# A change to a kernel

A Trainium2 kernel in raw Bass. Each change is traced through the code before it is run; then its result is given, and at the end why.

## The inputs

From the reference program:

~~~python
D_MODEL = 1024
BATCH = 1
SEQ = 1024
DEPTH = 1
D_MIX = D_MODEL
RWKV_HEAD = 64
RWKV_HEADS = 8
RWKV_WIDTH = RWKV_HEADS * RWKV_HEAD
DECAY_LORA = 64
ICLR_LORA = 64
GATE_LORA = 128
MLA_HEADS = 8
MLA_NOPE = 64
MLA_ROPE = 32
MLA_V = 64
MLA_WIDTH = MLA_HEADS * MLA_V
Q_LORA = 384
KV_LORA = 256
ROPE_BASE = 10000.0
ATTN_BLOCK = 128
D_FF = 4 * D_MODEL
ALPHA = (2 * DEPTH) ** 0.25
BETA = (8 * DEPTH) ** -0.25
LN_EPS = 1e-5
RMS_EPS = 1e-6
GN_EPS = 64e-5
RWKV_SPLITS = [RWKV_WIDTH, RWKV_WIDTH, RWKV_WIDTH, DECAY_LORA, ICLR_LORA, GATE_LORA]
MLA_SPLITS = [Q_LORA, KV_LORA, MLA_ROPE]
RWKV_COLS = sum(RWKV_SPLITS)
MLA_COLS = sum(MLA_SPLITS)
IN_COLS = RWKV_COLS + MLA_COLS
kernel_name = "hymba_rwkv7_mla_deepnorm_layer"
_drawn_inputs = setup_inputs
def setup_inputs(seed: int = 0) -> dict:
    key = jax.random.key(seed)
    ks = jax.random.split(key, 26)
    f32 = jnp.float32
    nrm = lambda k, shape, s: jax.random.normal(k, shape, f32) * s
    L = DEPTH
    x = jax.random.normal(ks[0], (BATCH, SEQ, D_MODEL), f32)
    offset = jax.random.randint(ks[1], (BATCH, 1), 0, 4096, dtype=jnp.int32)
    positions = (offset + jnp.arange(SEQ, dtype=jnp.int32)[None, :]).astype(jnp.int32)
    return {
        "x": x,
        "positions": positions,
        "w_in": nrm(ks[2], (L, D_MODEL, IN_COLS), D_MODEL ** -0.5),
        "shift_mu": jax.random.uniform(ks[3], (L, RWKV_COLS), f32),
        "decay_w0": jax.random.uniform(ks[4], (L, RWKV_WIDTH), f32, -5.0, 1.0),
        "decay_w2": nrm(ks[5], (L, DECAY_LORA, RWKV_WIDTH), 0.1),
        "iclr_a0": nrm(ks[6], (L, RWKV_WIDTH), 0.5),
        "iclr_a2": nrm(ks[7], (L, ICLR_LORA, RWKV_WIDTH), 0.1),
        "gate_g2": nrm(ks[8], (L, GATE_LORA, RWKV_WIDTH), GATE_LORA ** -0.5),
        "k_k": 0.85 + nrm(ks[9], (L, RWKV_WIDTH), 0.05),
        "k_a": 1.0 + nrm(ks[10], (L, RWKV_WIDTH), 0.05),
        "r_k": nrm(ks[11], (L, RWKV_HEADS, RWKV_HEAD), 0.1),
        "lnx_g": 1.0 + nrm(ks[12], (L, RWKV_WIDTH), 0.1),
        "lnx_b": nrm(ks[13], (L, RWKV_WIDTH), 0.01),
        "q_norm_g": 1.0 + nrm(ks[14], (L, Q_LORA), 0.1),
        "w_uq": nrm(ks[15], (L, Q_LORA, MLA_HEADS * (MLA_NOPE + MLA_ROPE)), Q_LORA ** -0.5),
        "kv_norm_g": 1.0 + nrm(ks[16], (L, KV_LORA), 0.1),
        "w_ukv": nrm(ks[17], (L, KV_LORA, MLA_HEADS * (MLA_NOPE + MLA_V)), KV_LORA ** -0.5),
        "w_out": nrm(ks[18], (L, D_MIX, D_MODEL), BETA * D_MIX ** -0.5),
        "ln1_g": 1.0 + nrm(ks[19], (L, D_MODEL), 0.1),
        "ln1_b": nrm(ks[20], (L, D_MODEL), 0.01),
        "w_ffn1": nrm(ks[21], (L, D_MODEL, D_FF), D_MODEL ** -0.5),
        "w_ffn2": nrm(ks[22], (L, D_FF, D_MODEL), BETA * D_FF ** -0.5),
        "ln2_g": 1.0 + nrm(ks[23], (L, D_MODEL), 0.1),
        "ln2_b": nrm(ks[24], (L, D_MODEL), 0.01),
    }
def setup_inputs(seed=0):
    import zlib
    import numpy as np
    out = dict(_drawn_inputs(seed))
    spreads = {}
    factors = {'decay_w2': 5.632,
     'k_k': 61.592,
     'k_a': 17.667,
     'lnx_g': 8.275,
     'lnx_b': 64.0,
     'q_norm_g': 8.0,
     'kv_norm_g': 7.917,
     'ln1_b': 5.671,
     'ln2_b': 5.711}
    for name, (base, spread) in spreads.items():
        noise = np.random.default_rng([zlib.crc32(name.encode()), seed]).standard_normal(out[name].shape)
        drawn = base * np.exp(spread * noise) if base else spread * noise
        out[name] = __import__('jax').numpy.asarray(drawn.astype(out[name].dtype))
    for name, factor in factors.items():
        out[name] = (out[name] * factor).astype(out[name].dtype)
    return out
~~~

## The kernel

This version passes the check below. Parts that the changes do not touch are left out, as marked.

~~~python
from contextlib import ExitStack
import numpy as np
import concourse.bass as bass
from concourse import mybir
ALU = mybir.AluOpType
ACT = mybir.ActivationFunctionType
F32 = mybir.dt.float32
F32R = mybir.dt.float32r
I32 = mybir.dt.int32
AX_X = mybir.AxisListType.X
P = 128
D = 1024
S = 1024
KT = D // P
TT = S // P
HALF = 512
# ... lines 17 to 60 left out
    def wait(self, n=None):
# ... lines 62 to 73 left out
def sems(nc, ctx, *names):
    return [ctx.enter_context(nc.semaphore(n)) for n in names]
def project3(nc, outs, w_hi, w_lo, r_hi, r_lo, tiles):
    for kt in range(tiles):
        for n, (w, r) in enumerate(((w_hi, r_hi), (w_hi, r_lo), (w_lo, r_hi))):
# ... lines 79 to 96 left out
        last = nc.tensor.matmul(out[:, c, tt, :], square[:, tt * P:(tt + 1) * P], ones_block[:, 0:P:HD],
                                start=True, stop=True)
# ... lines 99 to 113 left out
def input_projection(nc, mem, k, t, x, w_in, positions):
    x_tok = mem.at("x_tok", 38 + 48, [P, TT, D])
    x_hi = mem.at("xT_hi", 118, [P, KT, S], F32R)
    x_lo = mem.at("xT_lo", 150, [P, KT, S], F32R)
    w_raw = [mem.at(f"win_raw{j}", 182 + 4 * j, [P, KT, P]) for j in range(2)]
    w_hi = [mem.at(f"win_hi{j}", 190 + 4 * j, [P, KT, P], F32R) for j in range(2)]
    w_lo = [mem.at(f"win_lo{j}", 198 + 4 * j, [P, KT, P], F32R) for j in range(2)]
    hT, cols, ident, ps = k.hT, k.cols, k.ident, k.ps
# ... lines 122 to 175 left out
    with ExitStack() as ctx:
        consts_in, cols_in, xT_ready, xhi_done, xlo_done, keep_done = sems(
# ... lines 178 to 180 left out
        w_split = sems(nc, ctx, "a_w_split0", "a_w_split1")
        w_whi = sems(nc, ctx, "a_w_hi0", "a_w_hi1")
        slab_mm = sems(nc, ctx, "a_slab_mm0", "a_slab_mm1")
# ... lines 184 to 203 left out
        def _(sp):
# ... lines 205 to 213 left out
            sp.dma_start(pos[:], positions.to_broadcast([P, S])).then_inc(pos_in, 16)
            def load(j, n):
                if n < TRIPS:
                    sp.wait_ge(w_split[j], n)
                    sp.dma_start(w_raw[j][:], w_in[2 * PAIR[n] + j]).then_inc(w_in_sem[j], 16)
            def slab_leaves(j, n):
                if n >= FIRST_ROT:
                    sp.wait_ge(h_mixed[j], n + 1)
                    slab = 2 * PAIR[n] + j
                    dst = k.r_d[:, slab - T_R, :] if slab < T_K else k.v_d[:, slab - T_V, :]
                    sp.dma_start(dst, rotating[j][:]).then_inc(slab_out[j], 16)
            def later_weights():
                sp.wait_ge(a_mm, RT)
                sp.wait_ge(decayed, 2 * RT)
                sp.wait_ge(cum_out, 16 * RT)
                sp.wait_ge(low_mm, RT - 1)
                sp.wait_ge(beta_out[0], 16 * RT // 2)
                for src, at, raw in ((t["w_uq"], slice(HD, HD + ROPE), k.w_rot[0]),
                                     (t["w_ukv"], slice(0, HD), k.w_key[0])):
                    heads = src[:, :, :, at].rearrange("h p c n -> p c h n")
                    for c in range(heads.shape[1]):
                        sp.dma_start(raw[:, c, :, :], heads[:, c, :, :]).then_inc(up_in, 16)
            load(0, 1)
            for n in range(TRIPS):
                c = n - FIRST_C
                if n:
                    slab_leaves(1, n - 1)
                load(1, n + 1)
                if n == 0:
                    sp.dma_start(w_lora[:], t["w_lora"]).then_inc(lora_in, 16)
                    sp.dma_start(chunk_mask[:], t["chunk_mask"]).then_inc(lora_in, 16)
                if 0 < c <= RT:
                    sp.wait_ge(keys_decayed, c)
                    sp.dma_start(k.kk_d[:, c - 1, :], all_of(kk)).then_inc(kk_out, 16)
                    sp.wait_ge(beta_ready, c)
                    sp.dma_start(k.beta_d[:, c - 1, :], all_of(beta[(c - 1) % 2])).then_inc(beta_out[(c - 1) % 2], 16)
                if 0 <= c < RT:
                    sp.wait_ge(cum_done, c + 1)
                    sp.dma_start(k.cum_d[:, c, :], all_of(cum)).then_inc(cum_out, 16)
                slab_leaves(0, n)
                load(0, n + 2)
                if n == FIRST_C:
                    sp.wait_ge(rotated, 1)
                    for j in range(4):
                        for i, part in enumerate((pe32, sw32)):
                            sp.dma_start(k.trig_d[i, 32 * j:32 * j + 32, :], trig[part, :]).then_inc(trig_out, 16)
                if n == TRIPS - 1:
                    later_weights()
                if 0 <= c < RT:
                    sp.wait_ge(blend_done, c + 1)
                    sp.dma_start(k.key_d[:, c, :], hT[:, T_K + c, :]).then_inc(key_out, 16)
                if 0 < c <= RT:
                    sp.wait_ge(low_ready, c)
                    for p in range(2):
                        sp.dma_start(matrices(k.low_d)[c - 1, :, p].rearrange("m r j -> r m j"), low[own[p], :, :])\
                            .then_inc(low_out, 16)
            sp.wait_ge(low_mm, RT)
            sp.wait_ge(beta_out[1], 16 * RT // 2)
            heads = t["w_ukv"][:, :, :, HD:P].rearrange("h p c n -> p c h n")
            for c in range(KVLT):
                sp.dma_start(k.w_val[0][:, c, :, :], heads[:, c, :, :]).then_inc(val_in, 16)
            slab_leaves(1, TRIPS - 1)
            for j in range(2):
                sp.wait_ge(slab_out[j], 16 * (TRIPS - FIRST_ROT))
                sp.wait_ge(beta_out[j], 16 * RT // 2)
            sp.wait_ge(kk_out, 16 * RT)
            sp.wait_ge(key_out, 16 * RT)
            sp.wait_ge(low_out, 32 * RT)
            sp.wait_ge(trig_out, 16 * 8)
        @block.tensor
        def _(pe):
            mm = nc.tensor.matmul
            pe.wait_ge(consts_in, 16)
            for g in range(2):
                for tt in range(4):
                    pe.wait_ge(x_in[4 * g + tt], 16)
                    for kt in range(KT):
                        if g and tt == 0:
                            pe.wait_ge(xlo_done, kt + 1)
                        last = nc.tensor.transpose(ps[:, kt, tt * P:(tt + 1) * P],
# ... lines 294 to 301 stand in the diff
                    if kt == at:
                        between()
                    for i, (w, r) in enumerate(((w_hi, x_hi), (w_hi, x_lo), (w_lo, x_hi))):
                        for b in range(2):
                            last = mm(ps[:, 2 * j + b, :], w[j][:, kt, :], r[:, kt, b * HALF:(b + 1) * HALF],
                                      start=kt == 0 and i == 0, stop=kt == KT - 1 and i == 2)
                last.then_inc(slab_mm[j], 1)
            def latent_sums():
                pe.wait_ge(init, 1)
                for n in range(2):
                    pe.wait_ge(summed, n + 1)
                    for b in range(2):
                        last = mm(ps[:, 4 + 2 * n + b, :], ones[:], square[:, n, b * HALF:(b + 1) * HALF],
                                  start=True, stop=True)
                    last.then_inc(sum_mm, 1)
            def key_sums(cs, j, n):
                def go():
                    pe.wait_ge(h_mixed[j], n)
                    pe.wait_ge(ones_in, 16)
                    for c in cs:
                        pe.wait_ge(keys_squared, c + 1)
                        head_stats(nc, sums(c), key_square[c], k.ones_block, c).then_inc(keys_summed, 1)
                return go
            def lora(c):
                if c == 0:
                    pe.wait_ge(lora_in, 32)
                    pe.wait_ge(tanh_done, 1)
                    pe.wait_ge(rooted, 2)
                if c >= 1:
                    pe.wait_ge(logw_done, c)
                    pe.wait_ge(rate_done, c)
                    pe.wait_ge(kk_done, c)
                if c >= 2:
                    pe.wait_ge(low_ready, c - 1)
                for i, (bank, done) in enumerate(((Z, z_mm), (A_, a_mm))):
                    for b in range(2):
                        last = mm(ps[:, bank + b, :], w_lora[:, i, c * P:(c + 1) * P],
                                  hT[:, T_WA, b * HALF:(b + 1) * HALF], start=True, stop=True)
                    last.then_inc(done, 1)
            def spread_norm(c):
                pe.wait_ge(rate_done, c + 1)
                pe.wait_ge(wide_done, c + 1)
                spread_stats(nc, [ps[:, W, :], ps[:, W + 1, :]], wide, ident).then_inc(spread, 1)
            def low_products(c):
                pe.wait_ge(logw_done, min(c + 2, RT))
                pe.wait_ge(keys_decayed, c + 1)
                pe.wait_ge(beta_ready, c + 1)
                for m in range(NC_):
                    for rows in own:
                        last = mm(flat(X)[rows, m * CH:(m + 1) * CH], beta[c % 2][rows, m, :], kk[rows, m, :],
                                  start=True, stop=True)
                last.then_inc(low_mm, 1)
            for n in range(TRIPS):
                c = n - FIRST_C
                if 0 <= c < RT:
# ... lines 357 to 363 stand in the diff
                if n == 3:
                    latent_sums()
                if 0 < c <= RT:
                    low_products(c - 1)
                if 0 <= c < RT:
                    spread_norm(c)
                if n == 6:
                    pe.wait_ge(keys_rooted, RT)
                if n in (4, 5):
                    slab(n, 1, 4, key_sums((n - 4,), 0, n + 1))
                else:
                    slab(n, 1)
            pe.wait_ge(latents_lo, QLT + KVLT)
            for done, (w, at, tiles) in enumerate(((k.w_rot, Z, range(QLT)), (k.w_key, A_, range(QLT, QLT + KVLT)))):
                pe.wait_ge(up_lo, done + 1)
                if at == Z:
                    pe.wait_ge(low_ready, RT)
                else:
                    pe.wait_ge(kk_done, RT)
                up_product(nc, (ps[:, at, :], ps[:, at + 1, :]), w, 0, k.lat_hi, k.lat_lo, tiles)
        @block.scalar
        def _(act):
            A = nc.scalar.activation
            for n in range(2 * KT):
                g, kt = divmod(n, KT)
                act.wait_ge(xT_ready, n + 1)
                A(x_hi[:, kt, g * HALF:(g + 1) * HALF], ps[:, kt, :], ACT.Copy).then_inc(xhi_done, 1)
            act.wait_ge(keep_done, 1)
            def evict(n, j):
                act.wait_ge(slab_mm[j], n + 1)
                if n > FIRST_ROT:
                    act.wait_ge(slab_out[j], 16 * (n - FIRST_ROT))
                slab = 2 * PAIR[n] + j
                A(place(n, j), flat(2 * j), ACT.Identity, scale=keep[:, slab:slab + 1]).then_inc(h_scaled[j], 1)
            def key_squares(c):
                act.wait_ge(h_mixed[c % 2], 5 + c // 2)
                if c == 1:
                    act.wait_ge(keys_summed, 1)
                if c == 2:
                    act.wait_ge(latents_lo, QLT + KVLT)
                A(key_square[c][:], hT[:, T_K + c, :], ACT.Square, scale=cols[:, C_KK + c:C_KK + c + 1])\
                    .then_inc(keys_squared, 1)
            def key_root(c):
                act.wait_ge(keys_summed, c + 1 if c < 2 else RT)
                A(norm[:, c, :, :], sums(c)[:, c, :, :], ACT.Sqrt).then_inc(keys_rooted, 1)
            def round_latents(cs):
                for c in cs:
                    act.wait_ge(normed, c + 1)
                    A(k.lat_hi[c][:], hT[:, T_CQ + c, :], ACT.Copy).then_inc(latents_hi, 1)
            def rates(c):
                act.wait_ge(z_mm, c + 1)
                if c == 0:
                    act.wait_ge(normed, QLT)
                    act.wait_ge(rotated, 1)
                if c == 1:
                    act.wait_ge(spread, 1)
                    act.wait_ge(keys_summed, 2)
                if c >= 2:
                    act.wait_ge(low_out, 32 * (c - 1))
                    act.wait_ge(beta_out[c % 2], 16 * (c // 2))
                A(all_of(logw), flat(Z), ACT.Sigmoid, bias=cols[:, C_W0 + c:C_W0 + c + 1]).then_inc(logw_done, 1)
                act.wait_ge(a_mm, c + 1)
                A(all_of(beta[c % 2]), flat(A_), ACT.Sigmoid, bias=cols[:, C_A0 + c:C_A0 + c + 1]).then_inc(rate_done, 1)
                act.wait_ge(rate_done, c + 1)
                if c:
                    act.wait_ge(beta_ready, c)
                A(rate[:], all_of(beta[c % 2]), ACT.Identity, scale=cols[:, C_KA + c:C_KA + c + 1],
                  bias=keep_a[:, c:c + 1]).then_inc(key_rate, 1)
            def decays(c):
                act.wait_ge(cum_done, c + 1)
                if c:
                    act.wait_ge(keys_decayed, c)
                A(decay[:], cum[:], ACT.Exp, scale=-EXP_M05).then_inc(decayed, 1)
            def undecays(c):
                act.wait_ge(blend_done, c + 1)
                A(undecay[:], cum[:], ACT.Exp, scale=EXP_M05).then_inc(decayed, 1)
            evict(0, 0)
            evict(0, 1)
            evict(1, 0)
            evict(1, 1)
# ... lines 444 to 500 left out
        def _(dve):
# ... lines 502 to 505 left out
            def split(j, n):
                if n < TRIPS:
                    dve.wait_ge(w_in_sem[j], 16 * (n + 1))
                    split2(nc, dve, w_raw[j][:], w_hi[j][:], w_lo[j][:], w_whi[j], n + 1, w_split[j])
# ... lines 510 to 624 left out
            for g in range(2):
                cut = slice(g * HALF, (g + 1) * HALF)
                for kt in range(KT):
                    dve.wait_ge(xhi_done, g * KT + kt + 1)
                    V.tensor_tensor(x_lo[:, kt, cut], ps[:, kt, :], x_hi[:, kt, cut].bitcast(F32), ALU.subtract)\
                        .then_inc(xlo_done, 1)
# ... lines 631 to 676 left out
def mla(nc, mem, k, t):
    input_projection(nc, mem, k, t, *k.layer_in)
    hT, ident, ones, ps = k.hT, k.ident, k.ones, k.ps
# ... lines 680 to 775 left out
    with ExitStack() as ctx:
# ... lines 777 to 886 left out
        def _(pe):
            mm = nc.tensor.matmul
            def left(name):
# ... lines 890 to 892 left out
                elif kind == "rot":
# ... lines 894 to 908 left out
            def values(i, banks):
                for b in range(2):
                    at = slice((2 * i + b) * P, (2 * i + b + 1) * P)
                    for c in range(KVLT):
                        for n, (r, w) in enumerate(((lat_hi, w_val[1]), (lat_lo, w_val[1]), (lat_hi, w_val[2]))):
                            last = mm(ps[:, banks[b], :], r[QLT + c][:, at],
# ... lines 915 to 936 left out
            def s_item(h, qt):
                z = h % SETS
                if qt == S_ORDER[0]:
# ... lines 940 to 942 left out
                    elif h:
                        rows_out(h)
                q = q_hi[z][0:96, qt * P:(qt + 1) * P]
                for n, b in enumerate(BANKS[qt]):
# ... lines 947 to 950 left out
                    last = mm(ps[:, b, 0:width], q, k_hi[z][0:96, keys], start=True, stop=not diag)
                    if diag:
                        last = mm(ps[:, b, width - P:width], causal_r[:], ident_r[:], start=False, stop=True)
                    last.then_inc(item[b], 1)
            def m_item(h):
                for b in range(2):
# ... lines 957 to 959 left out
                    for n in range(4):
                        last = mm(ps[0:1, b, n * P:(n + 1) * P], top_r[:, 4 * b + n:4 * b + n + 1], ident_r[:],
                                  start=True, stop=True)
                    last.then_inc(item[b], 1)
            def st(h, kt):
# ... lines 965 to 970 left out
                for b in range(2):
# ... lines 972 to 978 left out
                    for n, (kk, qq) in enumerate(((k_hi, q_hi), (k_hi, q_lo), (k_lo, q_hi))):
                        last = mm(out, kk[z][0:97, keys], qq[z][0:97, q], start=n == 0, stop=n == 2 and not diag)
                    if diag:
                        last = mm(out[:, 0:P], ident_r[:], causal_r[:], start=False, stop=True)
                last.then_inc(st_ready, 1)
            def pv(h, kt):
# ... lines 985 to 988 left out
                for b in range(2):
# ... lines 990 to 992 left out
                    last = mm(ps[:, O[b], lo - b * HALF:HALF], pair[:, 64 * (h % 2):64 * (h % 2) + P],
                              probs[kt % 3][:, lo:(b + 1) * HALF], start=kt == 0, stop=kt == (3, 7)[b])
                last.then_inc(pv_done, 1)
            def sweep(h, more):
                turns = LATE_TURNS if h + 1 in LATE else TURNS
                def turn(what):
# ... lines 999 to 1002 left out
                    elif what == "m":
# ... lines 1004 to 1262 left out
        last = nc.tensor.matmul(outs[tt // 4][:, at:at + P], wide[:, tt * P:(tt + 1) * P], ident[:], start=True, stop=True)
# ... lines 1264 to 1270 left out
def rwkv_chunks(nc, mem, k):
    ident, ps = k.ident, k.ps
# ... lines 1273 to 1310 left out
    with ExitStack() as ctx:
# ... lines 1312 to 1345 left out
        def _(pe):
            mm = nc.tensor.matmul
            def rhs_step(n):
# ... lines 1349 to 1354 left out
                for c in range(RT):
                    for p in range(2):
                        mm(ps[own[p], B_RY, cols(c)], ks[q][own[p], c, A_, :], v_tok[q][own[p], c, :],
                           start=True, stop=False)
                    for p in range(2):
                        last = mm(ps[own[p], B_RY, cols(c)], kk_all[own[p], c, now(n)], state[q][own[p], c, :],
                                  start=False, stop=True)
                last.then_inc(rhs_mm, 1)
            def sa_step(n):
                pe.wait_ge(rhs_ready, n + 1)
                pe.wait_ge(xt_up, n + 1)
                for c in range(RT):
                    for p in range(2):
                        last = mm(ps[own[p], B_SA, cols(c)], inv_t[n % 3][own[p], c, :], rhs[own[p], c, :],
                                  start=True, stop=True)
                last.then_inc(sa_mm, 1)
            def state_step(n):
# ... lines 1372 to 1374 left out
                for c in range(RT):
                    for p in range(2):
                        mm(ps[own[p], B_SA, cols(c)], bk_tok[q][own[p], K, c, :], v_tok[q][own[p], c, :],
                           start=True, stop=False)
                    for p in range(2):
                        last = mm(ps[own[p], B_SA, cols(c)], bk_tok[q][own[p], B, c, :], u[own[p], c, :],
                                  start=False, stop=True)
                last.then_inc(s_mm, 1)
            def y_step(n):
                q, a = n % 2, n % 3
                for c in range(RT):
                    for p in range(2):
                        mm(ps[own[p], B_RY, cols(Y0 + c)], state[q][own[p], c, :], rd[a][own[p], c, :],
                           start=True, stop=False)
                    for p in range(2):
                        mm(ps[own[p], B_RY, cols(Y0 + c)], v_tok[q][own[p], c, :], ks[q][own[p], c, R, :],
                           start=False, stop=False)
                    for p in range(2):
                        last = mm(ps[own[p], B_RY, cols(Y0 + c)], u[own[p], c, :], bs[q][own[p], c, :],
                                  start=False, stop=True)
                last.then_inc(y_mm, 1)
            def scores_step(m):
# ... lines 1397 to 1401 left out
                for c in range(RT):
                    for p in range(2):
                        mm(ps[own[p], B_KS, cols(2 * c + A_)], kd[q][own[p], c, :], kk_all[own[p], c, now(m)],
                           start=True, stop=True)
                    for p in range(2):
                        mm(ps[own[p], B_KS, cols(2 * c + R)], kd[q][own[p], c, :], rd[a][own[p], c, :],
                           start=True, stop=True)
                    for p in range(2):
                        last = mm(ps[own[p], B_B, cols(c)], beta[own[p], c, now(m)], rd[a][own[p], c, :],
                                  start=True, stop=True)
                last.then_inc(scores_mm, 1)
            def transposes(m):
# ... lines 1414 to 1419 left out
                for c in range(RT):
                    for p in range(2):
                        mm(ps[own[p], B_BKT, cols(B * RT + c)], beta[own[p], c, now(m)], k.eye[own[p], :],
                           start=True, stop=True)
                    for p in range(2):
                        mm(ps[own[p], B_BKT, cols(K * RT + c)], kd[q][own[p], c, :], k.eye[own[p], :],
# ... lines 1426 to 1430 left out
                for c in range(RT):
                    for p in range(2):
                        last = mm(ps[own[p], B_V, cols(c)], hT[own[p], T_V + c, now(m)], centre[own[p], :],
                                  start=True, stop=True)
                last.then_inc(tr_done, 1)
            def product(bank, lhsT, rhs_of, at=0):
                for c in range(RT):
                    for p in range(2):
                        last = mm(ps[own[p], bank, cols(at + c)], lhsT[own[p], c, :], rhs_of[own[p], c, :],
# ... lines 1440 to 1512 left out
        def _(dve):
# ... lines 1514 to 1553 left out
            def last_head_split(n):
# ... lines 1555 to 1558 left out
                elif n == 1:
# ... lines 1560 to 1607 left out
def mix_ffn(nc, mem, k, t, out):
    ps, x1, ident = k.ps, k.x1, k.ident
# ... lines 1610 to 1617 left out
    w_hi = mem.at("wout_hi", 126, [P, KT, D], F32R)
    w_lo = mem.at("wout_lo", 158, [P, KT, D], F32R)
# ... lines 1620 to 1628 left out
    x_hi, x_lo = k.x1T_hi, k.x1T_lo
# ... lines 1630 to 1642 left out
    MOVING = {
        "p1": (lambda kt: x_hi[:, kt, LO], lambda kt: x_lo[:, kt, LO]),
        "p2": (lambda kt: x_hi[:, HK + kt, LO], lambda kt: x_lo[:, HK + kt, LO]),
        "p3": (lambda kt: x_hi[:, HK + kt, HI], lambda kt: x_lo[:, HK + kt, HI]),
        "p4": (lambda kt: t_hi[4][:, kt, :], lambda kt: t_lo[4][:, kt, :]),
        "p5": (lambda kt: x_hi[:, kt, HI], lambda kt: x_lo[:, kt, HI]),
# ... lines 1649 to 1696 left out
    READ = {"p1": 1, "p6": 1, "p7": 2, "p5": 4, "p3": 5, "p2": 6, "p4": 7}
# ... lines 1698 to 1739 left out
    banks = lambda b, n: ps[:, b:b + n, :]
    with ExitStack() as ctx:
        x_in, rows_in, init, w_whi, w_split, mix_mm, mixed, var_done, sd_done, scaled, normed, last_normed = sems(
# ... lines 1743 to 1771 left out
        def _(sp):
# ... lines 1773 to 1775 left out
            for i in range(AHEAD, KT):
                sp.wait_ge(w_split, i - AHEAD + 1)
# ... lines 1778 to 1809 left out
            sp.wait_ge(w_split, KT)
# ... lines 1811 to 1884 left out
        def _(pe):
            def products(tt, kts):
                tok, bank = slice(tt * P, (tt + 1) * P), mix_bank(tt)
                for kt in kts:
                    y_hi, y_lo = y(kt)
                    for n, (a, w) in enumerate(((y_hi, w_hi), (y_hi, w_lo), (y_lo, w_hi))):
# ... lines 1891 to 1926 left out
            def early(i):
                pe.wait_ge(w_split, i + 1)
# ... lines 1929 to 1945 left out
            def plain(u, i, cut, kts):
                if cut == LO:
                    right = lambda kt: (x_hi[:, kt, LO], x_lo[:, kt, LO])
                else:
                    right = lambda kt: (t_hi[4][:, kt, :], t_lo[4][:, kt, :]) if kt < HK else (x_hi[:, kt, HI], x_lo[:, kt, HI])
# ... lines 1951 to 1989 left out
            for c in range(RT):
# ... lines 1991 to 1996 left out
                pe.wait_ge(w_split, 5 + c)
# ... lines 1998 to 2054 left out
            for u in range(PLAIN, NU):
                for name in ORDER:
# ... lines 2057 to 2059 left out
                    elif 4 <= n < 8:
                        pe.wait_ge(relu0, n + 1)
                    elif n >= 8:
# ... lines 2063 to 2096 left out
        def _(act):
# ... lines 2098 to 2105 left out
            def squares(h, c):
# ... lines 2107 to 2109 left out
                elif h:
                    act.wait_ge(spread, RT - 1 + c)
                A(square[c % 2][:], y_all[:, c, half[h]], ACT.Square).then_inc(sq_done, 1)
            def out_high(i):
                if i >= AHEAD:
                    act.wait_ge(w_in[i % AHEAD], 16 * (i // AHEAD))
                A(w_hi[:, W_ORDER[i], :], w_raw[i % AHEAD][:], COPY).then_inc(w_whi, 1)
# ... lines 2117 to 2165 left out
            for kt in range(KT):
                act.wait_ge(xlo_ready, kt + 1)
                A(xt_raw[:, kt, :], ps[:, kt % 4, :], COPY).then_inc(xraw_done, 1)
                A(x_hi[:, kt, LO], ps[:, kt % 4, :], COPY).then_inc(xlow_hi, 1)
# ... lines 2170 to 2173 left out
            def second_half(kt):
# ... lines 2175 to 2178 left out
                A(x_hi[:, HK + kt, HI], ps[:, b22_bank(kt), :], COPY).then_inc(b22_hi, 1)
            def high_t(n, kt):
                made = {1: t1_made, 2: t2_made, 3: t3_made, 4: t4_made}[n]
                src = {1: b12_raw[:, kt, :], 2: xt_raw[:, kt, :], 3: t3_raw[:, kt, :], 4: xt_raw[:, HK + kt, :]}[n]
                dst = x_hi[:, kt, HI] if n == 1 else t_hi[n][:, kt, :]
# ... lines 2184 to 2266 left out
        def _(dve):
# ... lines 2268 to 2278 left out
            def out_low(i):
                dve.wait_ge(w_whi, i + 1)
                V.tensor_tensor(w_lo[:, W_ORDER[i], :], w_raw[i % AHEAD][:], w_hi[:, W_ORDER[i], :].bitcast(F32), ALU.subtract)\
                    .then_inc(w_split, 1)
# ... lines 2283 to 2356 left out
            for tt in range(2, TT):
                if tt == TT - 1:
                    for kt in range(KT):
                        dve.wait_ge(xraw_done, kt + 1)
                        dve.wait_ge(xlow_hi, kt + 1)
                        V.tensor_tensor(x_lo[:, kt, LO], xt_raw[:, kt, :], x_hi[:, kt, LO].bitcast(F32), ALU.subtract)\
# ... lines 2363 to 2380 left out
            def second_half(kt):
# ... lines 2382 to 2385 left out
                V.tensor_tensor(x_lo[:, HK + kt, HI], ps[:, b22_bank(kt), :], x_hi[:, HK + kt, HI].bitcast(F32), ALU.subtract)\
                    .then_inc(b22_lo, 1)
                V.tensor_tensor(t3_raw[:, kt, :], ps[:, b22_bank(kt), :], b12_raw[:, kt, :], ALU.subtract).then_inc(t3_made, 1)
            def low_t(n, kt):
                src = {1: b12_raw[:, kt, :], 2: xt_raw[:, kt, :], 3: t3_raw[:, kt, :], 4: xt_raw[:, HK + kt, :]}[n]
                hi, lo = (x_hi[:, kt, HI], x_lo[:, kt, HI]) if n == 1 else (t_hi[n][:, kt, :], t_lo[n][:, kt, :])
# ... lines 2392 to 2471 left out
            def read(i):
# ... lines 2473 to 2479 left out
                elif i == 3:
# ... lines 2481 to 2484 left out
                elif i == 4:
# ... lines 2486 to 2543 left out
        def _(pool):
            G = nc.gpsimd
            step = k.pool_steps.on(pool)
            def sums(u):
# ... lines 2548 to 2551 left out
                elif u == 3:
# ... lines 2553 to 2671 left out
        k.ps = ctx.enter_context(nc.psum_tensor("banks", [P, 8, HALF], F32))
# ... lines 2673 to 2680 left out
def lay_out(i):
# ... lines 2682 to 2685 left out
    last = np.concatenate([np.zeros((D, HD), np.float32), pe, pe[:, swap]], axis=1)
# ... lines 2687 to 2705 left out
    merge = np.stack([m for mm in merge for m in (mm, mm.T)], axis=1).astype(np.int32)
# ... lines 2707 to 2730 left out
~~~

## The check

Each version is built for the chip and then run in the instruction-level simulator with its race detector on. The run must end, and the outputs must be finite and agree with the reference within bounds. A version can fail by a data race, a semaphore race, a deadlock, NaN or inf, wrong values, a read of memory that it has not written, or a refusal by the build. The simulator fills memory that was never written with NaN and refuses most reads of bytes that still belong to an earlier tile.

## Change 1, to the kernel above

~~~diff
--- before.py
+++ after.py
@@ -294,8 +294,15 @@
                                                    x_tok[:, 4 * g + tt, kt * P:(kt + 1) * P], ident[:])
                         if tt == 3:
                             last.then_inc(xT_ready, 1)
-            pe.wait_ge(xlo_done, 2 * KT)
-            pe.wait_ge(xhi_done, 2 * KT)
+            def first_slab():
+                pe.wait_ge(w_split[0], 1)
+                for b in range(2):
+                    for kt in range(KT):
+                        pe.wait_ge(xlo_done, KT + max(kt * b + 1, b + 1))
+                        for i, (w, r) in enumerate(((w_hi, x_hi), (w_hi, x_lo), (w_lo, x_hi))):
+                            last = mm(ps[:, b, :], w[0][:, kt, :], r[:, kt, b * HALF:(b + 1) * HALF],
+                                      start=kt == 0 and i == 0, stop=kt == KT - 1 and i == 2)
+                last.then_inc(slab_mm[0], 1)
             def slab(n, j, at=None, between=None):
                 pe.wait_ge(w_split[j], n + 1)
                 for kt in range(KT):
@@ -357,7 +364,9 @@
                     lora(c)
                 if n in (5, 6):
                     pe.wait_ge(keys_rooted, n - 4)
-                if n == 6:
+                if n == 0:
+                    first_slab()
+                elif n == 6:
                     slab(n, 0, 5, key_sums((2, 3), 1, 6))
                 else:
                     slab(n, 0)
~~~

### Trace

1. The diff, in order.
   - Hunk 1 deletes the PE waits `pe.wait_ge(xlo_done, 2 * KT)` and `pe.wait_ge(xhi_done, 2 * KT)` that stood after the transposes.
   - Hunk 1 adds `first_slab()`. It waits on `w_split[0]` and on `xlo_done` per `(b, kt)`, runs 2 × 8 × 3 matmuls into PSUM banks 0 and 1 from `w_hi[0]`, `w_lo[0]`, `x_hi`, `x_lo`, and increments `slab_mm[0]` once.
   - Hunk 2 calls `first_slab()` at trip 0 in place of `slab(0, 0)`. The `n == 6` and default branches stay.

2. What `xlo_done` counts. DVE runs `for g in range(2)`, `for kt in range(KT)`: `dve.wait_ge(xhi_done, g * KT + kt + 1)`, then a subtract that reads `ps[:, kt, :]` and `x_hi[:, kt, cut]`, writes `x_lo[:, kt, cut]` and increments `xlo_done`. With KT = 8, values 1 to 8 cover the columns 0:512 of kt = 0..7, and values 9 to 16 cover the columns 512:1024 of kt = 0..7. One instruction on one engine supplies each increment. The value 8 + m therefore means that the first half is complete and that the second half is complete for kt = 0..m-1.

3. The new thresholds, `KT + max(kt * b + 1, b + 1)`.
   - b = 0: `max(1, 1)` for every kt, so 9 each time.
   - b = 1: kt = 0 gives max(1, 2) = 2, so 10; kt = 1 gives 10; kt = 2 gives 11; kt = 4 gives 13; kt = 7 gives 16.
   - The largest value is 16 = 2 × KT, which the DVE loop reaches.

4. Is the moving operand written before each read? For b = 0 the reads are `r[:, kt, 0:512]`, all covered by 8, and the wait is 9. For b = 1 the reads are `r[:, kt, 512:1024]`, which need 8 + kt + 1: 9 for kt = 0 (wait 10), 10 for kt = 1 (wait 10), 13 for kt = 4 (wait 13), 16 for kt = 7 (wait 16). Every read is covered.

5. Does losing the `xhi_done` wait leave ACT's writes of `x_hi` unordered with PE? ACT writes `x_hi[:, kt, ...]` with `.then_inc(xhi_done, 1)`. DVE waits for that count before the subtract that increments `xlo_done`, and PE waits on `xlo_done`. The chain ACT to DVE to PE holds for each kt. The increments sit on the producing engine instructions, which the Trainium skill's PSUM page says fire on completion. The removed wait was implied by the chain.

6. Is bank 0 free when matmul b = 0, kt = 0 opens it with `start=True`? In group g = 1 the transposes put tokens 512:1024 of kt = 0 in bank 0. Its readers are ACT's `A(x_hi[:, kt, ...], ps[:, kt, :])` at n = 8 and DVE's subtract at g = 1, kt = 0. The latter produces `xlo_done` = 9, and ACT's read precedes it through `xhi_done` = 9. PE waits for 9, so both reads are finished. The PE transposes come earlier on the PE queue, and the TensorE page states that matmuls start and complete in program order.

7. Is bank 1 free at b = 1, kt = 0? Its second-group readers finish with `xlo_done` = 10. The plain index would give only 9 there, and `b + 1` raises it to 10. That is exactly the count needed, so this edge closes too.

8. Can a bank conflict arise while the other banks are still being read? During b = 0, PE writes only bank 0 while ACT and DVE may still read banks 1 to 7. During b = 1, PE writes only bank 1 while they may read banks 2 to 7. The PSUM page says that two engines collide only on the same bank and quadrant. No pair coincides.

9. Is there an SBUF overlap between PE's early reads and the writes still running? In b = 0, PE reads the columns 0:512 of `x_hi` and `x_lo`, while ACT and DVE write the columns 512:1024. In b = 1, PE reads at kt what is already complete, while the others write later kt. The bytes are disjoint in each case.

10. Accumulation. Per bank, `start` is set at kt = 0, i = 0 only, and `stop` at kt = 7, i = 2. Each bank holds 24 matmuls of one group covering 512 fp32 columns, which is one 2 KiB bank. Bank 0's group finishes before bank 1's opens, and clearing one bank leaves the other alone. The three products are the same triples as in `slab`, so the sums match apart from nothing: the order of kt and i within a bank is unchanged.

11. The count on `slab_mm[0]`. The old `slab(0, 0)` incremented it once after its last matmul, and `first_slab` also does so once, after b = 1, kt = 7, i = 2. ACT's `evict(0, 0)` waits for `slab_mm[0]` ≥ 1 and reads `flat(0)`, the two banks. Matmuls complete in program order, so bank 0 is finished as well. Later counts n + 1 stay aligned.

12. Weights. `pe.wait_ge(w_split[0], 1)` equals the old `w_split[j], n + 1` at j = 0, n = 0. The operands `w[0][:, kt, :]` are the same F32R tiles as `w[j][:, kt, :]`. In the inner loop `w` and `r` are the loop's own names, and `mm` is defined at the top of the PE body.

13. Could the new order of waits deadlock? The old order was `xlo_done`, then `w_split[0]`; the new order is the reverse. All transposes are already issued ahead of both. The `xlo_done` chain needs those transposes, ACT's copies and DVE. Where DVE places its first `split` is on left-out lines, but either placement produces both counts without a PE slab, because the old version also needed both before its first slab matmul.

14. What relied on the deleted waits afterwards? After `first_slab`, PE runs `slab(0, 1)` into banks 2 and 3. The last wait in `first_slab` is 16, so by then every bank read and every x tile is finished. Anything before it at trip 0 would be `lora(0)`, `low_products` or `spread_norm`, if `FIRST_C` were 0. `FIRST_C` is on a left-out line, but `lora(0)` waits for `tanh_done` and `rooted`, which come from projected slabs, so c is negative at n = 0.

15. Trip 6 and the rest. `if n == 0 / elif n == 6 / else` leaves 1..5 and 7 onward on `slab(n, 0)`, and the `keys_rooted` waits of this loop are separate `if`s: the one for `n in (5, 6)` before it, the one for `n == 6` after it. No branch is lost.

16. Weighing. The riskiest new access is the bank 1 write at b = 1, kt = 0, where the plain kt index would have come one count too early. `max(kt * b + 1, b + 1)` gives 10 there and closes it. No data, bank or semaphore fault remains on the printed lines, so the forecast is that the version passes.

Verdict before the run: it passes the check (chance of passing: 93 in 100).

### Result

The version passed the check. It also gave the right result on a Trainium2 chip.

## Why change 1 passed

A near version failed with a data race:

~~~text
PsumBankConflict: PSUM bank conflict (core 0): PE WRITE(banks) and the earlier Activation READ(banks) both use PSUM bank 1, partitions 0-31, and nothing orders them: the earlier instruction is Activation instruction #10 and engine PE is only synchronized with Activation instructions through #9.
Prior Instruction I-1682 : ACT Activation wait:S[a_xT_ready]>=10 out=[dt.float32r@xT_hi_86_set+1536:[[8192, 128], [1, 512]]] in=[dt.float32@banks_set+512:[[4096, 128], [1, 512]], 0, 1, 0] func=ActivationFunctionType.Copy  update:S[a_xhi_done]++1
[cut]
~~~

From that version to this one:

~~~diff
--- before.py
+++ after.py
@@ -299,5 +299,5 @@
                 for b in range(2):
                     for kt in range(KT):
-                        pe.wait_ge(xlo_done, KT * b + kt + 1 if b else max(kt + 1, KT + 1))
+                        pe.wait_ge(xlo_done, KT + max(kt * b + 1, b + 1))
                         for i, (w, r) in enumerate(((w_hi, x_hi), (w_hi, x_lo), (w_lo, x_hi))):
                             last = mm(ps[:, b, :], w[0][:, kt, :], r[:, kt, b * HALF:(b + 1) * HALF],
~~~

Bank 1 is where it could most easily break. In the second transpose group it holds kt = 1, and ACT reads it (`ps[:, kt, :]`, trip n = 9, the tenth copy, behind `act.wait_ge(xT_ready, n + 1)`), then DVE's subtract reads it. Only that subtract raises `xlo_done` to 8 + 2 = 10.

`first_slab` opens bank 1 at b = 1, kt = 0, where the moving operand alone would need just 9. `pe.wait_ge(xlo_done, KT + max(kt * b + 1, b + 1))` gives 8 + max(1, 2) = 10, so both readers are finished. The count also covers ACT, because DVE first waits on `xhi_done`.

The near version's expression gave `KT * b + kt + 1` = 9 there. From kt = 1 on both expressions give 9 + kt, and for b = 0 both give 9, so the single differing wait is the fault. The message says exactly this: PE's write and the read by Activation #10 (`wait:S[a_xT_ready]>=10`) meet in bank 1, with PE synchronized only through #9.

The rule, in the PSUM skill page and the message alike: a TensorE write and another engine's read of one bank and quadrant must be ordered. Before the change, the wait for `2 * KT` = 16 protected it.

The trace in hindsight. The cause was reached. Step 7 decided it: the plain index gives 9, bank 1's readers finish at 10, and `b + 1` supplies the 10. The recounts in steps 2, 3, 4 and 6 agree with the code. One clause of step 14 is false: with `FIRST_C` = 0, c would be 0 at trip 0, and `if 0 < c <= RT` would keep `low_products` from running; in the printed trip loop it and `spread_norm` also stand after the `first_slab()` call, so only `lora(0)` could come ahead of it. The forecast does not rest on that clause. Steps 13 and 14 lean on left-out lines: where DVE places its first split, and the value of `FIRST_C`; step 14 infers the latter from the waits of `lora(0)`. The run ended and passed, so no deadlock or early use of the banks arose from either. The near version's message confirms the bank 1 edge, and the chip's right result agrees.

To carry over. When one wait on the end of a drain is split into waits per tile, check each wait against both the operand being read and the PSUM bank being overwritten, since a loop's first write to a bank may need a higher count than its operand does.
